# A change to a kernel

A Trainium2 kernel in raw Bass. Each change is traced through the code before it is run; then its result is given, and at the end why.

## The inputs

From the reference program:

~~~python
D_MODEL = 1024
BATCH = 1
SEQ = 256
DEPTH = 1
CHUNK = 64
Q_BLOCK = 128
N_MEM = 256
EPS = 1e-6
SB_HD = 128
SB_HEADS = D_MODEL // SB_HD
SB_W = SB_HEADS * SB_HD
ML_HEADS = 4
ML_HD = D_MODEL // ML_HEADS
ML_W = ML_HEADS * ML_HD
X_HEADS = 4
X_HD = D_MODEL // X_HEADS
X_W = X_HEADS * X_HD
CONV_W = 4
D_FF = 4 * D_MODEL
N_BRANCH = 3
IN_SIZES = (SB_W, SB_W, SB_W, ML_W, ML_W, ML_W, ML_W, ML_HEADS, ML_HEADS, X_W, N_BRANCH * D_MODEL)
IN_SPLITS = tuple(int(v) for v in np.cumsum(IN_SIZES)[:-1])
N_IN = int(sum(IN_SIZES))
HEAD_DIM = 64
N_ATT_HEADS = 12
ATT_WIDTH = N_ATT_HEADS * HEAD_DIM
DILATED_PATTERNS = ((128, 1), (512, 4), (2048, 16))
ATT_BLOCK = 128
SSM_EXPAND = 2
SSM_INNER = SSM_EXPAND * D_MODEL
SSM_HEAD_DIM = 64
SSM_HEADS = SSM_INNER // SSM_HEAD_DIM
SSM_GROUPS = 8
SSM_STATE = 128
SSM_CONV = 4
SSM_CHUNK = 128
CONV_DIM = SSM_INNER + 2 * SSM_GROUPS * SSM_STATE
FFN_HIDDEN = 4 * D_MODEL
N_BRANCHES = 2
IN_PROJ_WIDTH = sum(IN_SPLITS_2)
def setup_inputs(seed=0):
    out = dict(first_inputs(seed))
    for name, value in second_inputs(seed + 1).items():
        if name != "x":
            out[name + "_2"] = value
    return out
def setup_inputs(seed=0):
    import zlib
    import numpy as np
    out = dict(_drawn_inputs(seed))
    spreads = {}
    factors = {'g_mix': 3.634,
     'b_gate': 8.0,
     'conv_b': 64.0,
     'ml_norm_g': 40.872,
     'g_mem': 8.0,
     'q_norm_g': 8.0,
     'k_norm_g': 8.0,
     'g_mlp': 8.453,
     'b_gate_2': 200.0,
     'conv_b_2': 200.0,
     'norm_mix_pre_w_2': 8.0,
     'dt_bias_2': 3.97,
     'd_skip_2': 64.0,
     'ssm_norm_w_2': 64.0,
     'norm_mix_post_w_2': 64.0,
     'norm_ffn_pre_w_2': 64.0,
     'norm_ffn_post_w_2': 64.0,
     'a_log_2': 3.349}
    for name, (base, spread) in spreads.items():
        noise = np.random.default_rng([zlib.crc32(name.encode()), seed]).standard_normal(out[name].shape)
        drawn = base * np.exp(spread * noise) if base else spread * noise
        out[name] = jnp.asarray(drawn.astype(out[name].dtype))
    for name, factor in factors.items():
        out[name] = (out[name] * factor).astype(out[name].dtype)
    return out
~~~

## The kernel

This version passes the check below. Parts that the changes do not touch are left out, as marked.

~~~python
import concourse.bass as bass
from concourse import mybir
from contextlib import ExitStack
FP32 = mybir.dt.float32
FP32R = mybir.dt.float32r
ALU = mybir.AluOpType
ACT = mybir.ActivationFunctionType
AXX = mybir.AxisListType.X
P = 128
T = 256
D = 1024
KT = D // P
CW = 256
EPS = 1e-6
SLOTS = 3
STAGES = (("cross", 12), ("stick", 12), ("mlstm", 16), ("gx", 8), ("gs", 8), ("gm", 8), ("out", 4), ("up", 16),
          ("down", 16), ("att", 9), ("ssm", 24), ("ga", 8), ("gq", 12), ("out2", 4), ("up2", 16), ("down2", 16))
def unit_tables():
    base, filled = {}, []
    for name, n in STAGES:
        base[name] = len(filled)
        filled += [not (name.startswith("down") or name in ("gx", "gs", "gm", "ga", "gq")) for k in range(n)]
    before = [sum(filled[v] for v in range(u % SLOTS, u, SLOTS)) for u in range(len(filled))]
    return base, filled, before
BASE, FILLED, BANKED = unit_tables()
SBQ, SBK, SBV, MLQ, MLK, MLV, MLO, MLI = (n * D for n in range(8))
XQ = MLI + 8
GATE = XQ + D
AQ, AK, AV = 0, 768, 1536
SZ = 2304
SX = SZ + 2048
SB_ = SX + 2048
SC = SB_ + 1024
SDT = SC + 1024
GATE2 = SDT + 32
H0, M0, Y0 = 0, 8, 16
H2, M2 = M0, H0
YSB, YML, YX = Y0, Y0 + 8, Y0 + 16
YAT, YSS = Y0, Y0 + 6
U0 = 8
SQ = 4400
OPND = 40
TAB = 40 * KT + 20
PARAM_TILES = (
    (("conv_w_2", 128),),
    (("conv_w", 64), ("conv_b", 16), ("g_mix", 8), ("g_mem", 8), ("g_mlp", 8), ("ml_norm_g", 8),
     ("q_norm_g", 2), ("k_norm_g", 2), ("norm_mix_pre_w_2", 8)),
    (("conv_b_2", 32), ("ssm_norm_w_2", 16), ("norm_mix_post_w_2", 8),
     ("norm_ffn_pre_w_2", 8)),
)
# ... lines 51 to 53 left out
        at = 0
# ... lines 55 to 59 left out
    def __init__(self, eng, sem):
        self.eng, self.sem, self.n = eng, sem, 0
# ... lines 62 to 65 left out
def build(nc, a, out):
    ctx = ExitStack()
    with ctx:
        def sb(name, shape, dt=FP32):
            return ctx.enter_context(nc.sbuf_tensor(name, shape, dt))
        sems = {}
        def S(name):
            if name not in sems:
                sems[name] = ctx.enter_context(nc.semaphore(name))
            return sems[name]
        raw = sb("raw", [P, SLOTS, KT, CW])
        w_hi = sb("w_hi", [P, SLOTS, KT, CW], FP32R)
        w_lo = sb("w_lo", [P, SLOTS, KT, CW], FP32R)
        x_hi = sb("x_hi", [P, OPND, T], FP32R)
        x_lo = sb("x_lo", [P, OPND, T], FP32R)
        res = sb("res", [P, KT, T])
        mix = sb("mix", [P, KT, T])
        cst = sb("cst", [P, 3 * P + 2 * 384])
        ident, ones, later = (cst[:, n * P:(n + 1) * P] for n in range(3))
        strict3 = cst[:, 3 * P:3 * P + 384]
        incl3 = cst[:, 3 * P + 384:]
        pcol = sb("pcol", [P, 3 * P])
# ... lines 88 to 92 left out
        ps = ctx.enter_context(nc.psum_tensor("ps", [P, 8, 512], FP32))
        col = param_columns()
        def cells(at, *dims):
            n = 1
            for d in dims:
                n *= d
            v = arena[:, at:at + n]
            if len(dims) == 2:
                return v.rearrange("p (a b) -> p a b", a=dims[0])
            if len(dims) == 3:
                return v.rearrange("p (a b c) -> p a b c", a=dims[0], b=dims[1])
            return v
        def bank(b, *dims):
            v = ps[:, b, :]
            if len(dims) == 3:
                return v[:, 0:dims[0] * dims[1] * dims[2]].rearrange("p (a b c) -> p a b c", a=dims[0], b=dims[1])
            if len(dims) == 2:
                return v[:, 0:dims[0] * dims[1]].rearrange("p (a b) -> p a b", a=dims[0])
            return v[:, 0:dims[0]]
        def pc(name, k=0):
            return pcol[:, col[name] + k:col[name] + k + 1]
        def rows(t, at, n):
            return t[:, at:at + n, :]
        def need(eng, name, n):
            if n > 0:
                eng.wait_ge(S(name), n)
        eps = small[:, 0:1]
# ... lines 120 to 123 left out
        mem_row, mem_col = small[:, 384:640], small[:, 208:210]
        x_row = cells(7168, T)
# ... lines 126 to 132 left out
        w_in, w_in2 = a["w_in"][0], a["w_in_2"][0]
        def cols_of(w, k0, nk, at, n=CW):
            return w[k0 * P:(k0 + nk) * P, at:at + n].rearrange("(k p) n -> p k n", p=P)
        def halves(w, k0, at, nk=KT):
            h = nk // 2
            return [(cols_of(w, k0 + n, h, at), n, h, 0, CW) for n in (h, 0)]
        def load(eng, u, parts):
            s = u % SLOTS
            need(eng, f"w_split{s}", u // SLOTS)
            for src, k0, nk, c0, nc_ in parts:
                name = f"w_early{u}_{k0}" if u < 2 else f"w_in{s}"
                eng.dma_start(raw[:, s, k0:k0 + nk, c0:c0 + nc_], src).then_inc(S(name), 16)
        def split_hi(act, u):
            s, n = u % SLOTS, u // SLOTS
            act.wait_ge(S(f"w_in{s}"), n * 32 + (32 if s == 2 else 0))
            need(act, f"unit{s}", n)
            nc.scalar.copy(w_hi[:, s], raw[:, s]).then_inc(S(f"w_hi{s}"), 1)
        def split_lo(dve, u):
            s = u % SLOTS
            dve.wait_ge(S(f"w_hi{s}"), u // SLOTS + 1)
            nc.vector.tensor_tensor(w_lo[:, s], raw[:, s], w_hi[:, s].bitcast(FP32), ALU.subtract)\
                .then_inc(S(f"w_split{s}"), 1)
        def finished(eng, u):
            eng.wait_ge(S(f"unit{u % SLOTS}"), u // SLOTS + 1)
        def evacuated(eng, u):
            eng.wait_ge(S(f"bank{u % SLOTS}"), BANKED[u] + 1)
        def taken(u):
            return S(f"bank{u % SLOTS}")
        def unit_bank(u):
            return bank(u % SLOTS, 2, CW)
        def products(pe, u, o, at, tok, nk=KT, out_=None, start=True, stop=True, lo=None, k0=0):
            s = u % SLOTS
            dst = unit_bank(u)[:, o] if out_ is None else out_
            for k in range(k0, nk):
                if lo is not None:
                    name, before, per = lo
                    pe.wait_ge(S(name), before + k // per + 1)
                for m, (wt, xt) in enumerate(((w_hi, x_hi), (w_hi, x_lo), (w_lo, x_hi))):
                    if tok:
                        l, r = xt[:, at + k, o * P:(o + 1) * P], wt[:, s, k, :]
                    else:
                        l, r = wt[:, s, k, o * P:(o + 1) * P], xt[:, at + k, :]
                    last = nc.tensor.matmul(dst, l, r, start=start and k == 0 and m == 0,
                                            stop=stop and k == nk - 1 and m == 2)
            return last
# ... lines 178 to 186 left out
        memt = cells(5120, KT, T)
        c_kq, c_v, c_sq, c_r, c_kqn, c_p, c_pT = (cells(0, 4, T), cells(1024, 2, T), cells(1536, 4, T), cells(2560, 2, T),
                                                  cells(3072, 4, T), cells(4096, 2, T), cells(4608, 2, T))
# ... lines 190 to 197 left out
        def m_vo(j):
            return cells(1032 * (j % 2), 2, 516)
        def m_v(j, t):
            return m_vo(j)[:, t, 0:258]
        def m_o(j):
            return m_vo(j)[:, :, 258:514]
        def vo_banks(j):
            return sorted(U("mlstm", j, n, 4) % SLOTS for n in (2, 3))
        def m_num(t):
            return bank(4 + t, 258)
# ... lines 208 to 257 left out
        def U(stage, i, n=0, per=1):
            return BASE[stage] + per * i + n
        def cross_units(i):
            k, second, third = (U("cross", i, n, 3) for n in range(3))
            return (k, third, second) if i == 0 else (k, second, third)
        block = ctx.enter_context(nc.Block())
        @block.sync
        def _(sp):
            def quarters(dst, src, name):
                for n in (0, 4):
                    sp.dma_start(dst[:, n:n + 4], src[:, n:n + 4]).then_inc(S(f"{name}{n}"), 16)
            def wide_load(u, w, k0, at, nk=4):
                sp.wait_ge(S(f"w_split{u % SLOTS}"), u // SLOTS)
                per = nk // 2
                for k in (0, per):
                    sp.dma_start(wide(raw[:, u % SLOTS])[:, k:k + per], cols_of(w, k0 + k, per, at, 512))\
                        .then_inc(S(f"w_in{u % SLOTS}"), 16)
# ... lines 275 to 277 left out
            def deep(stage, w):
                for i in range(16):
                    load(sp, U(stage, i), halves(w, i % 4 * KT, i // 4 * CW))
            quarters(memt, a["mem_t"], "mem_in")
            for i in range(4):
                k, q, v = cross_units(i)
                mem_k = halves(a["w_mem_kv"][0], 0, i * CW)
                mem_v = halves(a["w_mem_kv"][0], 0, i * CW + D)
                x_q = halves(w_in, 0, i * CW + XQ)
                if i == 0:
                    load(sp, k, mem_k[::-1])
                    load(sp, v, mem_v[::-1])
                    quarters(res[:, :, :], a["x_t"], "x_in")
                    load(sp, q, x_q)
                else:
                    load(sp, k, mem_k)
                    load(sp, q, x_q)
# ... lines 295 to 393 left out
        def _(act):
            ahead = iter(range(len(FILLED)))
            chain = Chain(act, S("act_chain"))
            A = nc.scalar.activation
            def inv_rms(dst, src, n):
                chain(A(dst, src, ACT.Ln, bias=eps, scale=1.0 / n))
                return A(dst, dst, ACT.Exp, scale=-0.5)
            def tables():
                act.preload_act_table_set("natural_log_exp_and_others")
            def evac(u, dst, func=ACT.Copy):
                finished(act, u)
                A(dst, unit_bank(u), func).then_inc(taken(u), 1)
            def split():
                split_hi(act, next(ahead))
            act.dma_start(pcol[:, :], a["params"]).then_inc(S("pcol"), 16)
            tables()
            act.wait_ge(S("pcol"), 16)
            for b in range(4):
                act.wait_ge(S(f"mem_in{b // 2 * 4}"), 16)
                for k in (2 * b, 2 * b + 1):
                    last = A(x_hi[:, M0 + k], memt[:, k], ACT.Identity, scale=pc("g_mem", k))
                last.then_inc(S("mem_hi"), 1)
            act.dma_start(ident, a["consts"][:, 0:P]).then_inc(S("ident"), 16)
            def early_hi(u):
                next(ahead)
                for n in (0, 4):
                    act.wait_ge(S(f"w_early{u}_{n}"), 16)
                    A(w_hi[:, u, n:n + 4], raw[:, u, n:n + 4], ACT.Copy)\
                        .then_inc(S(f"w_hi{u}_half" if n == 0 else f"w_hi{u}"), 1)
            def x_square(b):
                v = slice(2 * b, 2 * b + 2)
                A(mix[:, v], res[:, v], ACT.Square).then_inc(S("x_sq"), 1)
            def x_normed(b):
                act.wait_ge(S("x_n"), b + 1)
                A(rows(x_hi, H0 + 2 * b, 2), mix[:, 2 * b:2 * b + 2], ACT.Copy).then_inc(S("xn_hi"), 1)
            early_hi(0)
            act.wait_ge(S("eps"), 1)
            act.wait_ge(S("mem_ss"), 1)
            inv_rms(mem_row, bank(6, T), D).then_inc(S("mem_rs"), 1)
            early_hi(1)
            for b in range(4):
                act.wait_ge(S(f"x_in{b // 2 * 4}"), 16)
                for k in (2 * b, 2 * b + 1):
                    last = A(x_hi[:, YSB + k], res[:, k], ACT.Identity, scale=pc("g_mix", k))
                last.then_inc(S("x_hi"), 1)
            x_square(0)
            x_square(1)
            split()
            act.dma_start(tab[:, :], a["thin"]).then_inc(S("tab"), 16)
            act.dma_start(cst[:, 2 * P:], a["consts"][:, 2 * P:]).then_inc(S("cst_in"), 16)
            x_square(2)
            x_square(3)
            def cross_v(i):
                u = cross_units(i)[2]
                if i == 0:
                    act.wait_ge(S("mem_col"), 1)
                finished(act, u)
                for t in range(2):
                    last = A(c_v[:, t], unit_bank(u)[:, t], ACT.Identity, scale=mem_col[:, t:t + 1])
                last.then_inc(taken(u), 1)
            def cross_square_k(i):
                evacuated(act, cross_units(i)[0])
                A(c_sq[:, 0:2], c_kq[:, 0:2], ACT.Square).then_inc(S("c_sq"), 1)
            cross_square_k(0)
            split()
            act.wait_ge(S("x_ss"), 1)
            inv_rms(x_row, bank(7, T), D).then_inc(S("x_rs"), 1)
            cross_v(0)
            split()
            def gate_logs():
                act.wait_ge(S("thin_b"), 1)
                chain(A(g_lf, g_zf, ACT.Abs))
                chain(A(g_lf, g_lf, ACT.Exp, scale=-1.0))
                A(g_lf, g_lf, ACT.Ln, bias=1.0).then_inc(S("thin_sp"), 1)
            def cross(i, j):
                evacuated(act, cross_units(j)[1])
                A(c_sq[:, 2:4], c_kq[:, 2:4], ACT.Square).then_inc(S("c_sq"), 1)
                split()
                act.wait_ge(S("c_ss"), j + 1)
                inv_rms(c_r, bank(3, 2, T), T).then_inc(S("c_r"), 1)
                split()
                if i == 4:
                    gate_logs()
                act.wait_ge(S("soft_mx"), j + 1)
                for t in range(2):
                    last = A(c_p[:, t], bank(4, 2, T)[:, t], ACT.Exp, bias=cx[:, t:t + 1], scale=1.0 / 16,
                             accum_out=cx[:, 2 + t:3 + t])
                last.then_inc(S("soft_p"), 1)
                if i < 4:
                    cross_square_k(i)
                split()
                if i == 1:
                    for b in range(4):
                        x_normed(b)
                act.wait_ge(S("soft_y"), j + 1)
                A(rows(x_hi, 2 * j + YX, 2), bank(6, 2, T), ACT.Copy).then_inc(S("y_hi"), 1)
                if i < 4:
                    cross_v(i)
                else:
                    evac(U("cross", i, 2, 3), s_v)
                    A(x_hi[:, M0 + 3], cst[:, P:3 * P], ACT.Copy).then_inc(S("sums_r"), 1)
            for i in range(1, 5):
                cross(i, i - 1)
            def stick_logs(j):
                act.wait_ge(S("s_z"), j + 1)
                A(s_e, ps[:, 3:5, 0:384], ACT.Abs, scale=P ** -0.5).then_inc(S("s_abs"), 1)
                act.wait_ge(S("s_abs"), j + 1)
                chain(A(s_e, s_e, ACT.Exp, scale=-1.0))
                A(s_p, s_e, ACT.Ln, bias=1.0).then_inc(S("s_sp"), 1)
# ... lines 503 to 522 left out
                    last = A(dst[:, n], pad[:, n, 0:T], ACT.Identity, bias=pc("conv_b" + name, tiles[n]),
                             scale=pc("conv_w" + name, tiles[n]))
# ... lines 525 to 662 left out
            def deep(dst, done0, stop, g=None):
                for b in range(16):
                    if b < stop:
                        split()
                    if b % 4 == 3:
                        act.wait_ge(S(f"deep{b // 4 % 2}"), b // 8 + done0 + 2)
                        if g is not None:
                            high(dst, g, b // 4, H0, "b_hi")
                        squares(dst, b // 4 * 2)
# ... lines 672 to 836 left out
        def _(dve):
            ahead = iter(range(len(FILLED)))
            chain = Chain(dve, S("dve_chain"))
            V = nc.vector
            tt, ts, stt = V.tensor_tensor, V.tensor_scalar, V.scalar_tensor_tensor
            def split():
                split_lo(dve, next(ahead))
            def evac(u, dst):
                finished(dve, u)
                V.tensor_copy(dst, unit_bank(u)).then_inc(taken(u), 1)
            def bc(v, n, at=1):
                v = v.unsqueeze(at)
                return v.broadcast_to([*v.shape[:at], n, *v.shape[at + 1:]])
            def low(at, src, hi_name, n, lo_name, k=2):
                dve.wait_ge(S(hi_name), n)
                tt(rows(x_lo, at, k), src, rows(x_hi, at, k).bitcast(FP32), ALU.subtract).then_inc(S(lo_name), 1)
            for n, name in enumerate(("p_used", "q_proj", "deep0", "deep1")):
                V.memset(small[:, 200 + n:201 + n], 0.0).then_inc(S(name), 1)
            def mem_pair(b):
                dve.wait_ge(S("mem_sq"), b + 1)
                v = cells(2048, KT, T)
                tt(v[:, 2 * b], v[:, 2 * b], v[:, 2 * b + 1], ALU.add).then_inc(S("mem_pair"), 1)
            for b in range(4):
                v = slice(2 * b, 2 * b + 2)
                dve.wait_ge(S(f"mem_in{b // 2 * 4}"), 16)
                tt(cells(2048, KT, T)[:, v], memt[:, v], memt[:, v], ALU.mult).then_inc(S("mem_sq"), 1)
                if b:
                    mem_pair(b - 1)
            mem_pair(3)
            dve.wait_ge(S("pcol"), 16)
            for b in range(4):
                dve.wait_ge(S("mem_hi"), b + 1)
                for k in (2 * b, 2 * b + 1):
                    last = stt(x_lo[:, M0 + k], memt[:, k], pc("g_mem", k), x_hi[:, M0 + k].bitcast(FP32),
                               ALU.mult, ALU.subtract)
                last.then_inc(S("mem_lo"), 1)
            def early_lo(u):
                next(ahead)
                for n in (0, 4):
                    dve.wait_ge(S(f"w_hi{u}_half" if n == 0 else f"w_hi{u}"), 1)
                    tt(w_lo[:, u, n:n + 4], raw[:, u, n:n + 4], w_hi[:, u, n:n + 4].bitcast(FP32), ALU.subtract)\
                        .then_inc(S(f"w_lo{u}_half" if n == 0 else f"w_split{u}"), 1)
            early_lo(0)
            early_lo(1)
            for b in range(4):
                dve.wait_ge(S("x_hi"), b + 1)
                for k in (2 * b, 2 * b + 1):
                    last = stt(x_lo[:, YSB + k], res[:, k], pc("g_mix", k), x_hi[:, YSB + k].bitcast(FP32),
                               ALU.mult, ALU.subtract)
                last.then_inc(S("x_lo"), 1)
            def x_pair(b):
                dve.wait_ge(S("x_sq"), b + 1)
                tt(mix[:, 2 * b], mix[:, 2 * b], mix[:, 2 * b + 1], ALU.add).then_inc(S("x_pair"), 1)
            def x_normed(b):
                for k in (2 * b, 2 * b + 1):
                    last = stt(mix[:, k], res[:, k], pc("g_mix", k), x_row, ALU.mult, ALU.mult)
                last.then_inc(S("x_n"), 1)
            def cross_q(i):
                u = cross_units(i)[1]
                finished(dve, u)
                tt(c_kq[:, 2:4], unit_bank(u), bc(x_row, 2), ALU.mult).then_inc(taken(u), 1)
            def cross_k(i):
                u = cross_units(i)[0]
                if i == 0:
                    dve.wait_ge(S("mem_rs"), 1)
                finished(dve, u)
                if i == 0:
                    tt(c_kq[:, 0], unit_bank(u)[:, 0], mem_row, ALU.mult)
                    tt(c_kq[:, 1], bank(3, T), mem_row, ALU.mult).then_inc(taken(u), 1)
                else:
                    tt(c_kq[:, 0:2], unit_bank(u), bc(mem_row, 2), ALU.mult).then_inc(taken(u), 1)
            cross_k(0)
            dve.wait_ge(S("mem_ct"), 1)
            V.tensor_copy(mem_col, bank(5, 2, P)[:, :, 0:1].rearrange("p a b -> p (a b)")).then_inc(S("mem_col"), 1)
            x_pair(0)
            x_pair(1)
            split()
            x_pair(2)
            x_pair(3)
            split()
            dve.wait_ge(S("x_rs"), 1)
            cross_q(0)
            dve.wait_ge(S("tab"), 16)
            def gate_inputs():
                dve.wait_ge(S("thin_z"), 1)
                ts(g_zi, bank(7, T)[0:4], b_i, None, ALU.add)
                chain(ts(g_zf, bank(7, T)[32:36], b_f, None, ALU.add))
                tt(g_zi, g_zi, bank(7, T)[64:68], ALU.add)
                tt(g_zf, g_zf, bank(7, T)[96:100], ALU.add).then_inc(S("thin_b"), 1)
                dve.wait_ge(S("thin_b"), 1)
            def gate_rows():
# ... lines 928 to 935 left out
            def cross_pair(j, n):
                dve.wait_ge(S("c_sq"), 2 * j + n + 1)
                tt(c_sq[:, 2 * n], c_sq[:, 2 * n], c_sq[:, 2 * n + 1], ALU.add).then_inc(S("c_pair"), 1)
            cross_pair(0, 0)
            def cross(i, j):
                cross_pair(j, 1)
                if i == 1:
                    split()
                split()
                dve.wait_ge(S("c_r"), j + 1)
                for n in range(4):
                    g = pc(("k_norm_g", "q_norm_g")[n // 2], n % 2)
                    last = stt(c_kqn[:, n], c_kq[:, n], g, c_r[:, n // 2], ALU.mult, ALU.mult)
                last.then_inc(S("c_n"), 1)
                dve.wait_ge(S("c_n"), j + 1)
                if i < 4:
                    cross_k(i)
                else:
                    evac(U("cross", i, 0, 3), c_kq[:, 0:2])
                    gate_inputs()
                split()
                dve.wait_ge(S("soft_lg"), j + 1)
                chain(V.tensor_reduce(cx[:, 4:6], bank(4, 2, T), AXX, ALU.max, negate=True))
                ts(cx[:, 0:2], cx[:, 4:6], 1.0 / 16, None, ALU.mult).then_inc(S("soft_mx"), 1)
                if i == 4:
                    gate_rows()
                dve.wait_ge(S("soft_p"), j + 1)
                chain(V.reciprocal(cx[:, 6:8], cx[:, 2:4]))
                for t in range(2):
                    last = ts(c_p[:, t], c_p[:, t], cx[:, 6 + t:7 + t], None, ALU.mult)
                last.then_inc(S("soft_pn"), 1)
                for b in range(4):
                    if i == 1:
                        x_normed(b)
                    if i == 2:
                        low(H0 + 2 * b, mix[:, 2 * b:2 * b + 2], "xn_hi", b + 1, "xn_lo")
                dve.wait_ge(S("soft_t"), j + 1)
                V.tensor_copy(c_pT, bank(5, 2, T)).then_inc(S("soft_pt"), 1)
                if i < 4:
                    cross_q(i)
                else:
                    evac(U("cross", i, 1, 3), c_kq[:, 2:4])
                if i < 4:
                    cross_pair(i, 0)
                split()
                low(2 * j + YX, bank(6, 2, T), "y_hi", j + 1, "y_lo")
                if i == 4:
                    dve.wait_ge(S("thin_ct"), 1)
                    V.tensor_copy(acol, bank(7, 4, 4)[:, 0:2])
                    V.tensor_copy(m_em, bank(7, 4, 4)[:, 2:4]).then_inc(S("thin_col"), 1)
# ... lines 986 to 1024 left out
                        last = stt(dst[:, n], pad[:, n, m:m + T], pc("conv_w" + name, tiles[n] + stride * m),
                                   dst[:, n], ALU.mult, ALU.add)
# ... lines 1027 to 1193 left out
            def deep(stage, dst, add, n, stop, g=None):
                for b in range(16):
                    if b < stop:
                        split()
                    if b % 4 == 3:
                        c = b // 4
                        finished(dve, U(stage, b))
                        d, v = rows(dst, 2 * c, 2), ps[:, 3 + c % 2 * 2:5 + c % 2 * 2, 0:T]
                        last = tt(d, d, v, ALU.add) if add else V.tensor_copy(d, v)
                        last.then_inc(S(f"deep{c % 2}"), 1)
                        if g is not None:
                            lower(dst, g, c, 0, H0, ("b_hi", "b_lo"))
                        pair(n, c)
# ... lines 1207 to 1426 left out
        def _(pe):
            FP, TOK = False, True
            def mm(o, l, r, start=True, stop=True):
                return nc.tensor.matmul(o, l, r, start=start, stop=stop)
            def tr(o, i):
                return nc.tensor.transpose(o, i, ident[0:i.shape[0], 0:i.shape[0]])
# ... lines 1433 to 1435 left out
            def half(u, o, at, tok=FP, nk=KT, lo=None):
                if o == 0:
                    begin(u)
                last = products(pe, u, o, at, tok, nk, lo=lo)
                if o == 1:
                    last.then_inc(S(f"unit{u % SLOTS}"), 1)
# ... lines 1442 to 1447 left out
                    for o, dst in enumerate((unit_bank(u)[:, 0], bank(5, T))):
                        last = products(pe, u, o, at, FP, nk, out_=dst, stop=nk == KT, lo=lo, k0=k0)
                last.then_inc(S(f"unit{u % SLOTS}"), 1)
            def early(u, o, at, tok, kind, hi, lo):
                dst = bank(3, T) if u == 0 and o else unit_bank(u)[:, o]
                cols = slice(o * P, (o + 1) * P)
                wt, xt = ((w_hi, x_hi), (w_hi, x_lo), (w_lo, x_hi))[kind]
                for k in range(KT):
                    if kind == 1:
                        pe.wait_ge(S(lo), k // 2 + 1)
                    else:
                        name = ("w_hi", None, "w_lo")[kind]
                        if kind == 0:
                            pe.wait_ge(S(hi), k // 2 + 1)
                            pe.wait_ge(S(f"w_hi{u}_half" if k < 4 and u < 2 else f"w_hi{u}"), 1)
                        else:
                            pe.wait_ge(S(f"w_lo{u}_half" if k < 4 and u < 2 else f"w_split{u}"), 1)
                    if tok:
                        l, r = xt[:, at + k, cols], wt[:, u, k, :]
                    else:
                        l, r = wt[:, u, k, cols], xt[:, at + k, :]
                    last = nc.tensor.matmul(dst, l, r, start=kind == 0 and k == 0, stop=kind == 2 and k == KT - 1)
                return last
            pe.wait_ge(S("ones"), 1)
            for _ in range(14):
                mm(bank(4, P), ones, ones)
            for b in range(4):
                pe.wait_ge(S("mem_pair"), b + 1)
                last = mm(bank(6, T), ones, cells(2048, KT, T)[:, 2 * b], b == 0, b == 3)
            last.then_inc(S("mem_ss"), 1)
            k, q, v = cross_units(0)
            for kind in range(3):
                for o in range(2):
                    last = early(k, o, M0, FP, kind, "mem_hi", "mem_lo")
            last.then_inc(S(f"unit{k}"), 1)
            for kind in range(3):
                early(v, 0, M0, TOK, kind, "mem_hi", "mem_lo")
            pe.wait_ge(S("ident"), 16)
            pe.wait_ge(S("mem_rs"), 1)
            for t in range(2):
                last = tr(bank(5, 2, P)[:, t], mem_row[:, t * P:(t + 1) * P])
            last.then_inc(S("mem_ct"), 1)
            for kind in range(3):
                last = early(v, 1, M0, TOK, kind, "mem_hi", "mem_lo")
            last.then_inc(S(f"unit{v}"), 1)
            for kind in range(3):
                early(q, 0, YSB, FP, kind, "x_hi", "x_lo")
            for b in range(4):
                pe.wait_ge(S("x_pair"), b + 1)
                last = mm(bank(7, T), ones, mix[:, 2 * b], b == 0, b == 3)
            last.then_inc(S("x_ss"), 1)
            for kind in range(3):
                last = early(q, 1, YSB, FP, kind, "x_hi", "x_lo")
            last.then_inc(S(f"unit{q}"), 1)
            def gate_sums():
                pe.wait_ge(S("tab"), 16)
                pe.wait_ge(S("x_n"), 4)
                thin_products(((0, 4), (32, 4)), lambda k: thin[:, k], mix).then_inc(S("thin_z"), 1)
            def gate_columns():
                pe.wait_ge(S("thin_rows"), 1)
# ... lines 1508 to 1511 left out
            def cross_sums(j):
                pe.wait_ge(S("c_pair"), 2 * j + 2)
                for n in range(2):
                    last = mm(bank(3, 2, T)[:, n], ones, c_sq[:, 2 * n])
                last.then_inc(S("c_ss"), 1)
            def cross_logits(j):
                pe.wait_ge(S("c_n"), j + 1)
                for t in range(2):
                    for d in range(2):
                        last = mm(bank(4, 2, T)[:, t], c_kqn[:, 2 + d, t * P:(t + 1) * P], c_kqn[:, d], d == 0, d == 1)
                last.then_inc(S("soft_lg"), 1)
# ... lines 1523 to 1532 left out
                    for m in range(2):
                        last = mm(bank(6, 2, T)[:, d], c_v[:, m, d * P:(d + 1) * P], c_pT[:, m], m == 0, m == 1)
                last.then_inc(S("soft_y"), 1)
            pe.wait_ge(S("cst_in"), 16)
            for i in range(1, 5):
                k, q, v = (U("cross", i, n, 3) for n in range(3))
                mem, x = (M0, YSB) if i < 4 else (H0, H0)
                if i == 4:
                    pe.wait_ge(S("xn_lo"), 4)
                half(k, 0, mem)
                cross_sums(i - 1)
                if i == 4:
                    gate_sums()
                half(k, 1, mem)
                half(q, 0, x)
                cross_logits(i - 1)
                half(q, 1, x)
# ... lines 1550 to 1712 left out
            def deep(stage, done0):
                for b in range(16):
                    u, c = U(stage, b), b // 4
                    begin(u)
                    pe.wait_ge(S("f_lo"), 8 * done0 + 4 * (b % 4 + 1))
                    if b % 4 == 0:
                        pe.wait_ge(S(f"deep{c % 2}"), c // 2 + done0 + 1)
                    for o in range(2):
                        last = products(pe, u, o, U0 + KT * (b % 4), FP, out_=bank(3 + c % 2 * 2 + o, T),
                                        start=b % 4 == 0, stop=b % 4 == 3)
                    last.then_inc(S(f"unit{u % SLOTS}"), 1)
# ... lines 1724 to 1954 left out
INPUTS = ("x", "mem", "g_mix", "w_in", "b_if", "b_gate", "conv_w", "conv_b", "ml_norm_g", "g_mem", "w_mem_kv",
# ... lines 1956 to 1973 left out
PACKED = tuple(name for tile in PARAM_TILES for name, _ in tile)
def layouts(given):
    import numpy as np
    def turned(v):
        return np.ascontiguousarray(v[0].T.reshape(KT, P, T).transpose(1, 0, 2))
    params = np.zeros((3 * P, P), np.float32)
    for name, at in param_columns().items():
# ... lines 1981 to 1994 left out
def kernel(**inputs):
# ... lines 1996 to 2004 left out
    for name, v in given.items():
        if name not in ("x", "mem", "b_if", "dt_bias_2", "a_log_2", "d_skip_2") + PACKED:
            arrays[f"in_{name}"] = v
            a[name] = nc.dram_tensor(f"in_{name}", v.shape, mybir.dt.from_np(v.dtype), kind="ExternalInput").ap()
    a["rows"] = nc.dram_tensor("rows", (3, 32, T), FP32, kind="Internal").ap()
    out = nc.dram_tensor("out_0_dram", (1, T, D), FP32, kind="ExternalOutput").ap()
# ... lines 2011 to 2014 left out
~~~

## The check

Each version is built for the chip and then run in the instruction-level simulator with its race detector on. The run must end, and the outputs must be finite and agree with the reference within bounds. A version can fail by a data race, a semaphore race, a deadlock, NaN or inf, wrong values, a read of memory that it has not written, or a refusal by the build. The simulator fills memory that was never written with NaN and refuses most reads of bytes that still belong to an earlier tile. The race detector takes semaphore waits and drains, with what follows from them, as order. Queue order serves between TensorE's matmuls and transposes, except in the row-tile case below; on another engine it does not order a compute instruction's write after an earlier compute instruction's read, whatever the distance. It also counts as data races, when nothing orders them, two engines on one PSUM bank and 32-partition quadrant, reads included; two matmuls from different row tiles of one tiling mode into one bank and quadrant; and two Pool instructions in which different Q7 cores both read or both write the same 16 partitions, the cores being counted from each operand's start partition. A wait on an engine's compute instruction covers its earlier compute instructions. Most reads of SBUF or PSUM bytes last written under another tensor's name are refused, padding included.

## Change 1, to the kernel above

~~~diff
--- before.py
+++ after.py
@@ -42,9 +42,9 @@
 OPND = 40
 TAB = 40 * KT + 20
 PARAM_TILES = (
+    (("g_mix", 8), ("g_mem", 8), ("conv_w", 64), ("conv_b", 16), ("g_mlp", 8), ("ml_norm_g", 8),
+     ("q_norm_g", 2), ("k_norm_g", 2), ("norm_mix_pre_w_2", 8)),
     (("conv_w_2", 128),),
-    (("conv_w", 64), ("conv_b", 16), ("g_mix", 8), ("g_mem", 8), ("g_mlp", 8), ("ml_norm_g", 8),
-     ("q_norm_g", 2), ("k_norm_g", 2), ("norm_mix_pre_w_2", 8)),
     (("conv_b_2", 32), ("ssm_norm_w_2", 16), ("norm_mix_post_w_2", 8),
      ("norm_ffn_pre_w_2", 8)),
 )
@@ -140,11 +140,11 @@
             s = u % SLOTS
             need(eng, f"w_split{s}", u // SLOTS)
             for src, k0, nk, c0, nc_ in parts:
-                name = f"w_early{u}_{k0}" if u < 2 else f"w_in{s}"
+                name = f"w_early{u}_{k0}" if u < SLOTS else f"w_in{s}"
                 eng.dma_start(raw[:, s, k0:k0 + nk, c0:c0 + nc_], src).then_inc(S(name), 16)
         def split_hi(act, u):
             s, n = u % SLOTS, u // SLOTS
-            act.wait_ge(S(f"w_in{s}"), n * 32 + (32 if s == 2 else 0))
+            act.wait_ge(S(f"w_in{s}"), n * 32)
             need(act, f"unit{s}", n)
             nc.scalar.copy(w_hi[:, s], raw[:, s]).then_inc(S(f"w_hi{s}"), 1)
         def split_lo(dve, u):
@@ -263,9 +263,6 @@
         block = ctx.enter_context(nc.Block())
         @block.sync
         def _(sp):
-            def quarters(dst, src, name):
-                for n in (0, 4):
-                    sp.dma_start(dst[:, n:n + 4], src[:, n:n + 4]).then_inc(S(f"{name}{n}"), 16)
             def wide_load(u, w, k0, at, nk=4):
                 sp.wait_ge(S(f"w_split{u % SLOTS}"), u // SLOTS)
                 per = nk // 2
@@ -278,17 +275,22 @@
             def deep(stage, w):
                 for i in range(16):
                     load(sp, U(stage, i), halves(w, i % 4 * KT, i // 4 * CW))
-            quarters(memt, a["mem_t"], "mem_in")
+            def in_half(dst, src, name, n):
+                sp.dma_start(dst[:, n:n + 4], src[:, n:n + 4]).then_inc(S(f"{name}{n}"), 16)
             for i in range(4):
                 k, q, v = cross_units(i)
                 mem_k = halves(a["w_mem_kv"][0], 0, i * CW)
                 mem_v = halves(a["w_mem_kv"][0], 0, i * CW + D)
                 x_q = halves(w_in, 0, i * CW + XQ)
                 if i == 0:
-                    load(sp, k, mem_k[::-1])
+                    in_half(memt, a["mem_t"], "mem_in", 0)
+                    load(sp, k, mem_k[1:])
+                    in_half(memt, a["mem_t"], "mem_in", 4)
+                    load(sp, k, mem_k[:1])
                     load(sp, v, mem_v[::-1])
-                    quarters(res[:, :, :], a["x_t"], "x_in")
-                    load(sp, q, x_q)
+                    in_half(res, a["x_t"], "x_in", 0)
+                    in_half(res, a["x_t"], "x_in", 4)
+                    load(sp, q, x_q[::-1])
                 else:
                     load(sp, k, mem_k)
                     load(sp, q, x_q)
@@ -405,42 +407,56 @@
                 A(dst, unit_bank(u), func).then_inc(taken(u), 1)
             def split():
                 split_hi(act, next(ahead))
-            act.dma_start(pcol[:, :], a["params"]).then_inc(S("pcol"), 16)
+            act.dma_start(pcol[:, 0:16], a["params"][:, 0:16]).then_inc(S("pcol"), 16)
             tables()
             act.wait_ge(S("pcol"), 16)
-            for b in range(4):
+            def mem_high(b):
                 act.wait_ge(S(f"mem_in{b // 2 * 4}"), 16)
                 for k in (2 * b, 2 * b + 1):
                     last = A(x_hi[:, M0 + k], memt[:, k], ACT.Identity, scale=pc("g_mem", k))
-                last.then_inc(S("mem_hi"), 1)
-            act.dma_start(ident, a["consts"][:, 0:P]).then_inc(S("ident"), 16)
-            def early_hi(u):
-                next(ahead)
-                for n in (0, 4):
-                    act.wait_ge(S(f"w_early{u}_{n}"), 16)
-                    A(w_hi[:, u, n:n + 4], raw[:, u, n:n + 4], ACT.Copy)\
-                        .then_inc(S(f"w_hi{u}_half" if n == 0 else f"w_hi{u}"), 1)
+                last.then_inc(S("in_hi"), 1)
+            def mem_square(b):
+                v = slice(2 * b, 2 * b + 2)
+                A(cells(2048, KT, T)[:, v], memt[:, v], ACT.Square).then_inc(S("in_sq"), 1)
+            def early_half(u, n):
+                act.wait_ge(S(f"w_early{u}_{n}"), 16)
+                A(w_hi[:, u, n:n + 4], raw[:, u, n:n + 4], ACT.Copy)\
+                    .then_inc(S("w_hi_half" if n == 0 else f"w_hi{u}"), 1)
             def x_square(b):
                 v = slice(2 * b, 2 * b + 2)
-                A(mix[:, v], res[:, v], ACT.Square).then_inc(S("x_sq"), 1)
+                A(mix[:, v], res[:, v], ACT.Square).then_inc(S("in_sq"), 1)
             def x_normed(b):
                 act.wait_ge(S("x_n"), b + 1)
                 A(rows(x_hi, H0 + 2 * b, 2), mix[:, 2 * b:2 * b + 2], ACT.Copy).then_inc(S("xn_hi"), 1)
-            early_hi(0)
-            act.wait_ge(S("eps"), 1)
-            act.wait_ge(S("mem_ss"), 1)
-            inv_rms(mem_row, bank(6, T), D).then_inc(S("mem_rs"), 1)
-            early_hi(1)
+            for u in range(SLOTS):
+                next(ahead)
+            mem_high(0)
+            early_half(0, 0)
+            mem_square(0)
+            mem_high(2)
+            early_half(0, 4)
+            mem_square(1)
+            act.dma_start(ident, a["consts"][:, 0:P]).then_inc(S("ident"), 16)
+            early_half(1, 0)
+            mem_square(2)
+            early_half(1, 4)
+            mem_square(3)
             for b in range(4):
                 act.wait_ge(S(f"x_in{b // 2 * 4}"), 16)
                 for k in (2 * b, 2 * b + 1):
                     last = A(x_hi[:, YSB + k], res[:, k], ACT.Identity, scale=pc("g_mix", k))
-                last.then_inc(S("x_hi"), 1)
+                last.then_inc(S("in_hi"), 1)
+            act.dma_start(pcol[:, 16:], a["params"][:, 16:]).then_inc(S("pcol_rest"), 16)
+            early_half(2, 0)
+            early_half(2, 4)
+            act.wait_ge(S("eps"), 1)
+            act.wait_ge(S("in_ss"), 1)
+            inv_rms(mem_row, bank(6, T), D).then_inc(S("in_rs"), 1)
             x_square(0)
-            x_square(1)
-            split()
             act.dma_start(tab[:, :], a["thin"]).then_inc(S("tab"), 16)
             act.dma_start(cst[:, 2 * P:], a["consts"][:, 2 * P:]).then_inc(S("cst_in"), 16)
+            split()
+            x_square(1)
             x_square(2)
             x_square(3)
             def cross_v(i):
@@ -456,10 +472,9 @@
                 A(c_sq[:, 0:2], c_kq[:, 0:2], ACT.Square).then_inc(S("c_sq"), 1)
             cross_square_k(0)
             split()
-            act.wait_ge(S("x_ss"), 1)
-            inv_rms(x_row, bank(7, T), D).then_inc(S("x_rs"), 1)
+            act.wait_ge(S("in_ss"), 2)
+            inv_rms(x_row, bank(7, T), D).then_inc(S("in_rs"), 1)
             cross_v(0)
-            split()
             def gate_logs():
                 act.wait_ge(S("thin_b"), 1)
                 chain(A(g_lf, g_zf, ACT.Abs))
@@ -491,7 +506,9 @@
                     cross_v(i)
                 else:
                     evac(U("cross", i, 2, 3), s_v)
+                    act.wait_ge(S("cst_in"), 16)
                     A(x_hi[:, M0 + 3], cst[:, P:3 * P], ACT.Copy).then_inc(S("sums_r"), 1)
+            act.wait_ge(S("pcol_rest"), 16)
             for i in range(1, 5):
                 cross(i, i - 1)
             def stick_logs(j):
@@ -852,41 +869,57 @@
                 tt(rows(x_lo, at, k), src, rows(x_hi, at, k).bitcast(FP32), ALU.subtract).then_inc(S(lo_name), 1)
             for n, name in enumerate(("p_used", "q_proj", "deep0", "deep1")):
                 V.memset(small[:, 200 + n:201 + n], 0.0).then_inc(S(name), 1)
+            def fold(sq, a, b, name):
+                return tt(sq[:, a], sq[:, a], sq[:, b], ALU.add).then_inc(S(name), 1)
             def mem_pair(b):
-                dve.wait_ge(S("mem_sq"), b + 1)
-                v = cells(2048, KT, T)
-                tt(v[:, 2 * b], v[:, 2 * b], v[:, 2 * b + 1], ALU.add).then_inc(S("mem_pair"), 1)
-            for b in range(4):
-                v = slice(2 * b, 2 * b + 2)
+                dve.wait_ge(S("in_sq"), b + 1)
+                fold(cells(2048, KT, T), 2 * b, 2 * b + 1, "mem_pair")
+            def mem_fold(b):
+                dve.wait_ge(S("in_pair"), 3 + b)
+                fold(cells(2048, KT, T), 0, 2 * b, "mem_pair")
+            def mem_high(b):
                 dve.wait_ge(S(f"mem_in{b // 2 * 4}"), 16)
-                tt(cells(2048, KT, T)[:, v], memt[:, v], memt[:, v], ALU.mult).then_inc(S("mem_sq"), 1)
-                if b:
-                    mem_pair(b - 1)
-            mem_pair(3)
-            dve.wait_ge(S("pcol"), 16)
-            for b in range(4):
-                dve.wait_ge(S("mem_hi"), b + 1)
+                for k in (2 * b, 2 * b + 1):
+                    last = ts(x_hi[:, M0 + k], memt[:, k], pc("g_mem", k), None, ALU.mult)
+                last.then_inc(S("mem_hi_v"), 1)
+            def mem_low(b):
+                dve.wait_ge(S(("in_hi", "mem_hi_v")[b % 2]), b // 2 + 1)
                 for k in (2 * b, 2 * b + 1):
                     last = stt(x_lo[:, M0 + k], memt[:, k], pc("g_mem", k), x_hi[:, M0 + k].bitcast(FP32),
                                ALU.mult, ALU.subtract)
-                last.then_inc(S("mem_lo"), 1)
-            def early_lo(u):
+                last.then_inc(S("in_lo"), 1)
+            def early_half(u, n):
+                dve.wait_ge(S("w_hi_half" if n == 0 else f"w_hi{u}"), u + 1 if n == 0 else 1)
+                tt(w_lo[:, u, n:n + 4], raw[:, u, n:n + 4], w_hi[:, u, n:n + 4].bitcast(FP32), ALU.subtract)\
+                    .then_inc(S("w_lo_half" if n == 0 else f"w_split{u}"), 1)
+            for u in range(SLOTS):
                 next(ahead)
-                for n in (0, 4):
-                    dve.wait_ge(S(f"w_hi{u}_half" if n == 0 else f"w_hi{u}"), 1)
-                    tt(w_lo[:, u, n:n + 4], raw[:, u, n:n + 4], w_hi[:, u, n:n + 4].bitcast(FP32), ALU.subtract)\
-                        .then_inc(S(f"w_lo{u}_half" if n == 0 else f"w_split{u}"), 1)
-            early_lo(0)
-            early_lo(1)
+            dve.wait_ge(S("pcol"), 16)
+            mem_high(1)
+            mem_low(0)
+            mem_low(1)
+            early_half(0, 0)
+            mem_high(3)
+            mem_low(2)
+            mem_low(3)
+            early_half(0, 4)
+            early_half(1, 0)
+            early_half(1, 4)
             for b in range(4):
-                dve.wait_ge(S("x_hi"), b + 1)
+                mem_pair(b)
+            for b in range(1, 4):
+                mem_fold(b)
+            for b in range(4):
+                dve.wait_ge(S("in_hi"), 2 + b + 1)
                 for k in (2 * b, 2 * b + 1):
                     last = stt(x_lo[:, YSB + k], res[:, k], pc("g_mix", k), x_hi[:, YSB + k].bitcast(FP32),
                                ALU.mult, ALU.subtract)
-                last.then_inc(S("x_lo"), 1)
+                last.then_inc(S("in_lo"), 1)
+            early_half(2, 0)
+            early_half(2, 4)
             def x_pair(b):
-                dve.wait_ge(S("x_sq"), b + 1)
-                tt(mix[:, 2 * b], mix[:, 2 * b], mix[:, 2 * b + 1], ALU.add).then_inc(S("x_pair"), 1)
+                dve.wait_ge(S("in_sq"), 4 + b + 1)
+                tt(mix[:, 2 * b], mix[:, 2 * b], mix[:, 2 * b + 1], ALU.add).then_inc(S("in_pair"), 1)
             def x_normed(b):
                 for k in (2 * b, 2 * b + 1):
                     last = stt(mix[:, k], res[:, k], pc("g_mix", k), x_row, ALU.mult, ALU.mult)
@@ -894,11 +927,15 @@
             def cross_q(i):
                 u = cross_units(i)[1]
                 finished(dve, u)
-                tt(c_kq[:, 2:4], unit_bank(u), bc(x_row, 2), ALU.mult).then_inc(taken(u), 1)
+                if i == 0:
+                    tt(c_kq[:, 2], unit_bank(u)[:, 0], x_row, ALU.mult)
+                    tt(c_kq[:, 3], bank(4, T), x_row, ALU.mult).then_inc(taken(u), 1)
+                else:
+                    tt(c_kq[:, 2:4], unit_bank(u), bc(x_row, 2), ALU.mult).then_inc(taken(u), 1)
             def cross_k(i):
                 u = cross_units(i)[0]
                 if i == 0:
-                    dve.wait_ge(S("mem_rs"), 1)
+                    dve.wait_ge(S("in_rs"), 1)
                 finished(dve, u)
                 if i == 0:
                     tt(c_kq[:, 0], unit_bank(u)[:, 0], mem_row, ALU.mult)
@@ -908,15 +945,18 @@
             cross_k(0)
             dve.wait_ge(S("mem_ct"), 1)
             V.tensor_copy(mem_col, bank(5, 2, P)[:, :, 0:1].rearrange("p a b -> p (a b)")).then_inc(S("mem_col"), 1)
-            x_pair(0)
-            x_pair(1)
-            split()
-            x_pair(2)
-            x_pair(3)
-            split()
-            dve.wait_ge(S("x_rs"), 1)
+            split()
+            for b in range(4):
+                x_pair(b)
+            dve.wait_ge(S("in_pair"), 7 + 4)
+            for b in (0, 4):
+                fold(mix, b, b + 2, "x_pair")
+            split()
+            dve.wait_ge(S("in_rs"), 2)
             cross_q(0)
             dve.wait_ge(S("tab"), 16)
+            dve.wait_ge(S("pcol_rest"), 16)
+            dve.wait_ge(S("cst_in"), 16)
             def gate_inputs():
                 dve.wait_ge(S("thin_z"), 1)
                 ts(g_zi, bank(7, T)[0:4], b_i, None, ALU.add)
@@ -939,8 +979,6 @@
             cross_pair(0, 0)
             def cross(i, j):
                 cross_pair(j, 1)
-                if i == 1:
-                    split()
                 split()
                 dve.wait_ge(S("c_r"), j + 1)
                 for n in range(4):
@@ -1448,57 +1486,69 @@
                     for o, dst in enumerate((unit_bank(u)[:, 0], bank(5, T))):
                         last = products(pe, u, o, at, FP, nk, out_=dst, stop=nk == KT, lo=lo, k0=k0)
                 last.then_inc(S(f"unit{u % SLOTS}"), 1)
-            def early(u, o, at, tok, kind, hi, lo):
-                dst = bank(3, T) if u == 0 and o else unit_bank(u)[:, o]
+            def early(u, o, at, tok, kind, hi, lo, ks=range(KT)):
+                dst = bank({0: 3, 2: 4}[u], T) if u != 1 and o else unit_bank(u)[:, o]
                 cols = slice(o * P, (o + 1) * P)
                 wt, xt = ((w_hi, x_hi), (w_hi, x_lo), (w_lo, x_hi))[kind]
-                for k in range(KT):
+                for k in ks:
                     if kind == 1:
-                        pe.wait_ge(S(lo), k // 2 + 1)
+                        pe.wait_ge(S("in_lo"), lo + k // 2 + 1)
                     else:
                         name = ("w_hi", None, "w_lo")[kind]
                         if kind == 0:
-                            pe.wait_ge(S(hi), k // 2 + 1)
-                            pe.wait_ge(S(f"w_hi{u}_half" if k < 4 and u < 2 else f"w_hi{u}"), 1)
+                            hi(k // 2)
+                            pe.wait_ge(S("w_hi_half" if k < 4 else f"w_hi{u}"), u + 1 if k < 4 else 1)
                         else:
-                            pe.wait_ge(S(f"w_lo{u}_half" if k < 4 and u < 2 else f"w_split{u}"), 1)
+                            pe.wait_ge(S("w_lo_half" if k < 4 else f"w_split{u}"), u + 1 if k < 4 else 1)
                     if tok:
                         l, r = xt[:, at + k, cols], wt[:, u, k, :]
                     else:
                         l, r = wt[:, u, k, cols], xt[:, at + k, :]
                     last = nc.tensor.matmul(dst, l, r, start=kind == 0 and k == 0, stop=kind == 2 and k == KT - 1)
                 return last
+            def mem_high(b):
+                pe.wait_ge(S(("in_hi", "mem_hi_v")[b % 2]), b // 2 + 1)
+            def x_high(b):
+                pe.wait_ge(S("in_hi"), 2 + b + 1)
             pe.wait_ge(S("ones"), 1)
             for _ in range(14):
-                mm(bank(4, P), ones, ones)
-            for b in range(4):
-                pe.wait_ge(S("mem_pair"), b + 1)
-                last = mm(bank(6, T), ones, cells(2048, KT, T)[:, 2 * b], b == 0, b == 3)
-            last.then_inc(S("mem_ss"), 1)
+                mm(bank(7, P), ones, ones)
             k, q, v = cross_units(0)
+            for h in (0, 4):
+                for kind in range(3):
+                    for o in range(2):
+                        last = early(k, o, M0, FP, kind, mem_high, 0, range(h, h + 4))
+            last.then_inc(S(f"unit{k}"), 1)
+            for o in range(2):
+                for kind in range(3):
+                    last = early(v, o, M0, TOK, kind, mem_high, 0)
+            last.then_inc(S(f"unit{v}"), 1)
+            pe.wait_ge(S("in_pair"), 7)
+            mm(bank(6, T), ones, cells(2048, KT, T)[:, 0]).then_inc(S("in_ss"), 1)
             for kind in range(3):
                 for o in range(2):
-                    last = early(k, o, M0, FP, kind, "mem_hi", "mem_lo")
-            last.then_inc(S(f"unit{k}"), 1)
-            for kind in range(3):
-                early(v, 0, M0, TOK, kind, "mem_hi", "mem_lo")
-            pe.wait_ge(S("ident"), 16)
-            pe.wait_ge(S("mem_rs"), 1)
-            for t in range(2):
-                last = tr(bank(5, 2, P)[:, t], mem_row[:, t * P:(t + 1) * P])
-            last.then_inc(S("mem_ct"), 1)
-            for kind in range(3):
-                last = early(v, 1, M0, TOK, kind, "mem_hi", "mem_lo")
-            last.then_inc(S(f"unit{v}"), 1)
-            for kind in range(3):
-                early(q, 0, YSB, FP, kind, "x_hi", "x_lo")
-            for b in range(4):
-                pe.wait_ge(S("x_pair"), b + 1)
-                last = mm(bank(7, T), ones, mix[:, 2 * b], b == 0, b == 3)
-            last.then_inc(S("x_ss"), 1)
-            for kind in range(3):
-                last = early(q, 1, YSB, FP, kind, "x_hi", "x_lo")
+                    last = early(q, o, YSB, FP, kind, x_high, 4)
+                if kind == 1:
+                    pe.wait_ge(S("ident"), 16)
+                    pe.wait_ge(S("in_rs"), 1)
+                    for t in range(2):
+                        turn = tr(bank(5, 2, P)[:, t], mem_row[:, t * P:(t + 1) * P])
+                    turn.then_inc(S("mem_ct"), 1)
             last.then_inc(S(f"unit{q}"), 1)
+            def x_sums():
+                pe.wait_ge(S("in_pair"), 7 + 6)
+                mm(bank(7, T), ones, mix[:, 0], True, False)
+                mm(bank(7, T), ones, mix[:, 4], False, True).then_inc(S("in_ss"), 1)
+            def by_kinds(u, o, at):
+                if o == 0:
+                    need(pe, f"bank{u % SLOTS}", BANKED[u])
+                for kind, (wt, xt) in enumerate(((w_hi, x_hi), (w_hi, x_lo), (w_lo, x_hi))):
+                    name = ("w_hi", "w_hi", "w_split")[kind]
+                    pe.wait_ge(S(f"{name}{u % SLOTS}"), u // SLOTS + 1)
+                    for k in range(KT):
+                        last = nc.tensor.matmul(unit_bank(u)[:, o], wt[:, u % SLOTS, k, o * P:(o + 1) * P], xt[:, at + k, :],
+                                                start=kind == 0 and k == 0, stop=kind == 2 and k == KT - 1)
+                return last
             def gate_sums():
                 pe.wait_ge(S("tab"), 16)
                 pe.wait_ge(S("x_n"), 4)
@@ -1533,17 +1583,22 @@
                     for m in range(2):
                         last = mm(bank(6, 2, T)[:, d], c_v[:, m, d * P:(d + 1) * P], c_pT[:, m], m == 0, m == 1)
                 last.then_inc(S("soft_y"), 1)
-            pe.wait_ge(S("cst_in"), 16)
             for i in range(1, 5):
                 k, q, v = (U("cross", i, n, 3) for n in range(3))
                 mem, x = (M0, YSB) if i < 4 else (H0, H0)
                 if i == 4:
                     pe.wait_ge(S("xn_lo"), 4)
-                half(k, 0, mem)
-                cross_sums(i - 1)
-                if i == 4:
-                    gate_sums()
-                half(k, 1, mem)
+                if i == 1:
+                    by_kinds(k, 0, mem)
+                    x_sums()
+                    by_kinds(k, 1, mem).then_inc(S(f"unit{k % SLOTS}"), 1)
+                    cross_sums(0)
+                else:
+                    half(k, 0, mem)
+                    cross_sums(i - 1)
+                    if i == 4:
+                        gate_sums()
+                    half(k, 1, mem)
                 half(q, 0, x)
                 cross_logits(i - 1)
                 half(q, 1, x)
~~~

### Trace

1. Hunks, in order.
- `PARAM_TILES`: tile 0 now begins with `g_mix`, `g_mem`; `pcol` columns move.
- `load`/`split_hi`: units 0 to 2 signal `w_early{u}_{k0}`; slot 2 loses its extra 32.
- SP: `quarters` becomes `in_half`; the first loads interleave with `mem_t`.
- ACT start-up: `pcol` in two DMAs; `mem_high`, `mem_square`, `early_half`; semaphores `in_hi`, `in_sq`, `w_hi_half`, `in_ss`, `in_rs`, `pcol_rest`; one `split()` removed; a `cst_in` wait added.
- DVE start-up: `fold`, `mem_pair`, `mem_fold`, `mem_high`, `mem_low`, `early_half`; semaphores `in_pair`, `mem_pair`, `mem_hi_v`, `in_lo`, `w_lo_half`.
- DVE `cross_q`, `x_pair`, two mix folds, `split()` counts; bank 4 is read for q half 1.
- PE: `early` gains `ks` and bank 4; warm-up goes to bank 7; new order for k, v, q; `x_sums`, `by_kinds`.

2. Parameters. `g_mix` takes columns 0 to 7 and `g_mem` 8 to 15, so `pcol[:, 0:16]` covers the two names that the start-up reads. Both engines that read them wait `S("pcol") >= 16`. The conv and norm columns come later; ACT and DVE each wait `pcol_rest` before `cross`. The body of `layouts` is partly left out, but it iterates over `param_columns()`, and `PACKED` follows `PARAM_TILES`. Nothing wrong here.

3. Weight counts. `cross_units(0)` gives k=0, q=2, v=1. Each of the units 0, 1, 2 signals `w_early{u}_0` and `w_early{u}_4`. Unit 3 (slot 0, n=1) is the first on `w_in0`: two DMAs, 32, and `split_hi` waits 1*32. Unit 5, slot 2, likewise waits 32, since unit 2 no longer adds to `w_in2`. Removing `32 if s == 2` therefore fits.

4. SP order. `mem_k` is `[(k0=4), (k0=0)]`; `mem_k[1:]` loads k0=0 and `mem_k[:1]` loads k0=4, both for unit 0, where `need` has n=0 and emits no wait. `x_q[::-1]` loads k0=0 first. All of these DMAs can be issued without another engine's help.

5. ACT first trips. `mem_high(0)` waits `mem_in0`, writes `x_hi[M0+0..1]`, `in_hi`=1. `early_half(0,0)`: `w_hi_half`=1. `mem_square(0)`: `in_sq`=1. `mem_high(2)` waits `mem_in4`, `in_hi`=2. `early_half(0,4)`: `w_hi0`=1. `mem_square(1)`: 2. Then `early_half(1,0)`: `w_hi_half`=2; `mem_square(2)`: 3; `w_hi1`=1; `mem_square(3)`: `in_sq`=4. The four x blocks bring `in_hi` to 6. `early_half(2,0)` and `(2,4)`: `w_hi_half`=3, `w_hi2`=1. Next comes `act.wait_ge(S("in_ss"), 1)`. Everything before that point needs only DMAs.

6. DVE first trips. `mem_high(1)` writes `x_hi[M0+2..3]`, `mem_hi_v`=1. `mem_low(0)` waits `in_hi`>=1, `mem_low(1)` waits `mem_hi_v`>=1, a wait on its own increment that orders the read of `x_hi`. `in_lo`=2. `early_half(0,0)` waits `w_hi_half`>=1; `w_lo_half`=1. `mem_high(3)`, `mem_low(2)` on `in_hi`>=2, `mem_low(3)` on `mem_hi_v`>=2: `in_lo`=4. `early_half(0,4)`: `w_split0`=1; `(1,0)`: `w_lo_half`=2; `(1,4)`: `w_split1`=1. ACT meets every one of these waits except those on `mem_hi_v`, which DVE's own `mem_high` meets.

7. DVE squares. `mem_pair(b)` waits `in_sq`>=b+1 for b=0..3, all reached, and runs `fold(cells(2048, KT, T), 2 * b, 2 * b + 1, "mem_pair")`. `fold` ends in `.then_inc(S(name), 1)`, so `mem_pair` rises to 4. Then `mem_fold(1)` does `dve.wait_ge(S("in_pair"), 3 + b)`, that is `in_pair`>=4. Which instructions raise `in_pair`?

8. `S(name)` keys one semaphore per string, so `mem_pair` and `in_pair` are different semaphores. The name `in_pair` is introduced by this change, and the diff holds every new use. The only increment is in `x_pair`: `ALU.add).then_inc(S("in_pair"), 1)`. The first call to `x_pair` stands on DVE after `mem_fold`, the x_lo loop, `early_half(2, ...)`, `cross_k(0)` and a `split()`. So the count is 0 when DVE waits for 4, and the sole incrementer is behind that wait in the same DVE program. DVE never proceeds.

9. Could the thresholds suggest another intent that closes the question? With 4 pair folds and 3 chain folds on `in_pair`, `mem_fold(1..3)` would wait 4, 5, 6 and PE would wait 7; `x_pair` then brings 11 (`7 + 4`) and the two mix folds 13 (`7 + 6`). The constants fit a count where all folds raise `in_pair`, yet the printed folds raise `mem_pair` and `x_pair`. Even the largest total of `in_pair` is 4, against waits for 7, 11 and 13.

10. The other engines. PE: the k products need `in_lo`>=4, `w_lo_half`>=1, `w_split0`, all available, so `unit0`=1; the v products need `w_lo_half`>=2 and `w_split1`, available, so `unit1`=1. PE then stops at `pe.wait_ge(S("in_pair"), 7)`. Hence `in_ss` stays 0 and ACT stops at its wait for 1. SP's load of unit 5 needs `w_split2`, which DVE never reaches, so SP stops too. Nothing releases any of them.

11. Does something fail earlier? Unit 0 writes banks 0 and 3, and v writes bank 1; the two v column halves run one after the other, so the second `start` clears no group still open. Bank 7 takes only the warm-up, and no other printed engine has reached a bank. Each counted semaphore so far has one incrementing engine (`in_hi` ACT, `mem_hi_v` and `in_lo` DVE, `w_hi_half` ACT, `w_lo_half` DVE). ACT squares write arena cells 2048 to 4095 while memt is 5120 to 7167; DVE reads the squares only behind `in_sq`. The `tensor_scalar` into FP32R `x_hi` has SBUF tensors and a `[P, 1]` scalar, an allowed form. The bodies of `constants` and `begin` are partly left out, and none of these points rests on them.

12. Weighing. The start-up up to the square folds holds together. The mismatch between `fold(..., "mem_pair")` and `wait_ge(S("in_pair"), 4)` is met on every schedule, and it starves DVE, PE, ACT and finally SP. The forecast is a deadlock, found when the simulator can make no more progress.

Verdict before the run: it deadlocks (chance of passing: 2 in 100).

### Result

The version deadlocked.

~~~text
DeadlockException: Deadlock detected!
simulate(): machine quiescent with 24 timeline(s) still parked — deadlock:
  core 0 I-2220: parked on SemWait { wait: SyncWait { sync_type: semaphore, id: 225, ant_name: Some("in_pair"), wait_mode: sem_ge_imm, wait_value: Some(4), wait_reg: None }, receive_overhead_ns: 7 }
  core 0 I-4205: parked on SemWait { wait: SyncWait { sync_type: semaphore, id: 225, ant_name: Some("in_pair"), wait_mode: sem_ge_imm, wait_value: Some(7), wait_reg: None }, receive_overhead_ns: 29 }
[cut]
~~~

## Trying a fix

Steps 7 to 10 found this. I-2220 fits `mem_fold(1)` waiting for `in_pair` 4, and I-4205 the PE wait for 7. Passing `"in_pair"` at all three `fold` calls supplies 4, 7, 11 and 13; lowering the waits would lose order between the folds. The rest is cut.

~~~diff
--- before.py
+++ after.py
@@ -874,8 +874,8 @@
             def mem_pair(b):
                 dve.wait_ge(S("in_sq"), b + 1)
-                fold(cells(2048, KT, T), 2 * b, 2 * b + 1, "mem_pair")
+                fold(cells(2048, KT, T), 2 * b, 2 * b + 1, "in_pair")
             def mem_fold(b):
                 dve.wait_ge(S("in_pair"), 3 + b)
-                fold(cells(2048, KT, T), 0, 2 * b, "mem_pair")
+                fold(cells(2048, KT, T), 0, 2 * b, "in_pair")
             def mem_high(b):
                 dve.wait_ge(S(f"mem_in{b // 2 * 4}"), 16)
@@ -951,5 +951,5 @@
             dve.wait_ge(S("in_pair"), 7 + 4)
             for b in (0, 4):
-                fold(mix, b, b + 2, "x_pair")
+                fold(mix, b, b + 2, "in_pair")
             split()
             dve.wait_ge(S("in_rs"), 2)
~~~

Four pair folds and three chain folds give 7, four `x_pair` calls give 11 and two mix folds give 13, which matches every wait. All increments come from DVE, so no semaphore race is expected. The `split()` counts and the reuse of banks 3, 4 and 7 hold on the printed lines. The remaining risk is a second fault behind the deadlock, such as a left-out reader of `cst` or `pcol` that relied on a removed wait. Chance of passing: 85 in 100.

The patched version passed the check.

The run confirms that `in_pair` now reaches every printed wait for it, and that no second fault stood behind the deadlock in this check; the patched version was not run on a chip. The patch cures the fault and gives up no part of the change. No changed line was tested alone, but the count needs all three: 4, then 3, then 2 after the four from `x_pair`. The check asked for no mending elsewhere.

## Why change 1 failed

A wait is met only by increments of the semaphore it names, and `S(name)` in the code makes one semaphore per string. Before the change PE waited on `mem_pair` and `x_pair`, the very names that DVE's pair sums raised. A chip would hang too: the Trainium skill's page on debugging hangs lists unsatisfiable semaphore waits as a cause (not run).

The trace in hindsight. The forecast was right, by the real cause; steps 7 and 8 decided it and hold. Step 5 is false in one point that does not change the forecast: `act.wait_ge(S("eps"), 1)` stands between `early_half(2, 4)` and the `in_ss` wait, so the `in_ss` wait is not next, and a wait for 1 whose producer is not printed cannot be counted as needing only DMAs. Step 10's claim that SP stops at unit 5 rests partly on a left-out load. Step 10 also passes over `pe.wait_ge(S("ones"), 1)`, whose producer is not printed; the message shows the wait for `in_pair` 7 parked, so PE had passed that wait. Step 11 is loose in calling the bodies of `constants` and `begin` partly left out: no line of either is printed. Step 11 asserted without a quoted rule that `ts` may write `x_hi`; the patched version keeps that line and passed.

To carry over. When a change merges several semaphores under one name, list every increment of that exact string, including names passed as arguments to a helper, and compare the running count with each wait in program order.
